# A change to a kernel

A Trainium2 kernel in raw Bass for eight cores. Each change is traced through the code before it is run; then its result is given, and at the end why.

## The inputs

From the reference program:

~~~python
D_MODEL = 1024
BATCH = 8
SEQ = 2048
DEPTH = 1
DEC_BATCH = 128
DEC_SEQ = 4
PAST_LEN = 16384
PAGE_SIZE = 128
MIX_WIDTH = D_MODEL
CONV_CH = MIX_WIDTH // 2
CONV_GROUPS = 8
MLP_CH = MIX_WIDTH - CONV_CH
MLP_HEADS = 8
MLP_HEAD_DIM = MLP_CH // MLP_HEADS
CONV_K = 3
CHUNK = 128
EPS = 1e-6
PROJ_WIDTH = 4 * CONV_CH + 3 * MLP_CH
kernel_name = "hybrid_shortconv_chunkmlp_adaln_step"
def setup_inputs(seed: int = 0) -> dict:
    key = jax.random.key(seed)
    ks = jax.random.split(key, 20)
    f = jnp.float32
    nrm = lambda k, shape: jax.random.normal(k, shape, f)
    inputs = {
        "x_prompt": nrm(ks[0], (BATCH, SEQ, D_MODEL)),
        "x_sample": nrm(ks[1], (DEC_BATCH, DEC_SEQ, D_MODEL)),
        "state_conv": nrm(ks[2], (DEPTH, DEC_BATCH, CONV_K - 1, CONV_CH)),
        "c_prompt": nrm(ks[3], (BATCH, D_MODEL)),
        "c_sample": nrm(ks[4], (DEC_BATCH, D_MODEL)),
        "w_ada": nrm(ks[5], (DEPTH, D_MODEL, 3 * D_MODEL)) * (0.5 * D_MODEL ** -0.5),
        "b_ada": nrm(ks[6], (DEPTH, 3 * D_MODEL)) * 0.02,
        "g_norm": 1.0 + 0.02 * nrm(ks[7], (DEPTH, D_MODEL)),
        "w_in": nrm(ks[8], (DEPTH, D_MODEL, PROJ_WIDTH)) * D_MODEL ** -0.5,
        "conv_w": nrm(ks[9], (DEPTH, CONV_K, CONV_CH)) * CONV_K ** -0.5,
        "g_v": 1.0 + 0.02 * nrm(ks[10], (DEPTH, MLP_CH)),
        "b_v": 0.02 * nrm(ks[11], (DEPTH, MLP_CH)),
        "w_s": nrm(ks[12], (DEPTH, MLP_HEADS, CHUNK, CHUNK)) * CHUNK ** -0.5,
        "b_s": 1.0 + 0.02 * nrm(ks[13], (DEPTH, MLP_HEADS, CHUNK)),
        "w_out": nrm(ks[14], (DEPTH, MIX_WIDTH, D_MODEL)) * MIX_WIDTH ** -0.5,
        "g_final": 1.0 + 0.02 * nrm(ks[15], (D_MODEL,)),
    }
    return inputs
~~~

## The kernel

This version passes the check below. Parts that the changes do not touch are left out, as marked.

~~~python
import numpy as np
import concourse.bass as bass
import concourse.mybir as mybir
from concourse.bass_utils import run_bass_kernel_spmd
F32 = mybir.dt.float32
BF16 = mybir.dt.bfloat16
ALU = mybir.AluOpType
AF = mybir.ActivationFunctionType
EPS = 1e-6
NCORES = 8
D = 1024
SEQ = 2048
NSAMP = 64
NPV = 44
BLOCKS = ((4, False), (4, False), (3, True), (3, False), (2, False))
class Op:
    __slots__ = ("eng", "fn", "deps", "is_dma", "needed", "sem", "val", "prev")
    def __init__(self, eng, fn, is_dma):
        self.eng = eng
        self.fn = fn
        self.is_dma = is_dma
        self.needed = False
# ... lines 23 to 26 left out
class Sched:
    COMPUTE = ("pe", "act", "dve", "pool")
    QUEUES = ("sp", "act", "pool")
    ALL = ("pe", "act", "dve", "pool", "sp")
    def __init__(self, nc, ndma, strict=True):
        self.nc = nc
        self.streams = {e: [] for e in self.ALL}
# ... lines 34 to 36 left out
        self.strict = strict
    def op(self, eng, fn, reads=(), writes=(), dma=False):
        o = Op(eng, fn, dma)
        self.nops = getattr(self, "nops", 0) + 1
        if self.nops > getattr(self, "limit", 10 ** 9):
            return o
        deps = {}
        for r in reads:
            w = self.last_w.get(r)
            if w is not None:
                deps[id(w)] = (w, "raw")
        for wr in writes:
            w = self.last_w.get(wr)
            if w is not None and id(w) not in deps:
                deps[id(w)] = (w, "waw")
            for rd in self.readers.get(wr, ()):
                if id(rd) not in deps:
                    deps[id(rd)] = (rd, "war")
        for d, kind in deps.values():
            if d is o:
                continue
            if (not d.is_dma) and (not dma) and d.eng == eng:
                if eng == "pe":
                    continue
                if kind != "raw" and not self.strict:
                    continue
            o.deps.append(d)
            d.needed = True
        for r in reads:
            self.readers.setdefault(r, []).append(o)
        for wr in writes:
            self.last_w[wr] = o
            self.readers[wr] = []
        self.streams[eng].append(o)
        return o
    def alias(self, new_res, old_res_list):
        rd = []
        for r in old_res_list:
            w = self.last_w.get(r)
            if w is not None:
                rd.append(w)
            rd.extend(self.readers.get(r, ()))
        self.readers.setdefault(new_res, []).extend(rd)
    def emit(self):
        nc = self.nc
        sems = {e: nc.alloc_semaphore(name=f"sem_{e}") for e in self.COMPUTE}
        dsems = {q: [nc.alloc_semaphore(name=f"dsem_{q}_{i}") for i in range(self.ndma[q])]
# ... lines 84 to 125 left out
        with nc.Block() as block:
            @block.tensor
            def _(eng):
                run("pe", eng)
            @block.scalar
            def _(eng):
                run("act", eng)
            @block.vector
            def _(eng):
                run("dve", eng)
# ... lines 136 to 139 left out
            def _(eng):
                run("sp", eng)
                for q in self.QUEUES:
                    last = {}
                    for o in streams[q]:
                        if o.is_dma:
                            last[o.sem.num] = (o.sem, o.val)
                    for sem, val in last.values():
                        eng.wait_ge(sem, val)
        return stats
class Alloc:
# ... lines 151 to 155 left out
    def __call__(self, name, shape, dtype):
        isz = 2 if dtype == BF16 else 4
        size = isz
        for s in shape[1:]:
# ... lines 160 to 169 left out
        self.res = res
def build_nc(limit=None):
    nc = bass.Bass("TRN2", target_bir_lowering=False)
    def din(name, shape):
        return nc.dram_tensor(name, list(shape), F32, kind="ExternalInput").ap()
    def dout(name, shape):
        return nc.dram_tensor(name, list(shape), F32, kind="ExternalOutput").ap()
# ... lines 177 to 184 left out
    pvec = din("pvec", [128, NPV])
    bada_g = din("bada_g", [D])
    g_v = din("g_v", [512])
    b_v = din("b_v", [512])
# ... lines 189 to 197 left out
    S = Sched(nc, ndma={"sp": 8, "act": 1, "pool": 40}, strict=True)
    if limit is not None:
        S.limit = limit
    A = Alloc(nc)
    def op(eng, fn, r=(), w=(), dma=False):
        return S.op(eng, fn, reads=r, writes=w, dma=dma)
    win_bf = A("win_bf", [128, 24, 8, 128], BF16)
    wv_bf = A("wv_bf", [128, 8, 512], BF16)
    wout_bf = A("wout_bf", [128, 2, 8, 512], BF16)
    hT = [A(f"hT{i}", [128, 8, 512], BF16) for i in range(2)]
    NXA = 2
    xa = [A(f"xa{i}", [128, D], F32) for i in range(NXA)]
    xn = [A(f"xn{i}", [128, D], BF16) for i in range(2)]
    junk = A("junk", [128, D], BF16)
    spad = [A(f"spad{j}", [128, 514], F32) for j in range(4)]
    ssamp = [A(f"ssamp{j}", [128, 16, 6], F32) for j in range(4)]
    gv_bc = A("gv_bc", [64, 512], F32)
    bv_bc = A("bv_bc", [64, 512], F32)
    gf_bc = A("gf_bc", [128, D], F32)
    gate_p = A("gate_p", [128, D], F32)
    gate_s = A("gate_s", [64, D], F32)
    bsT = A("bsT", [128, 4, 128], F32)
    bias2 = A("bias2", [128, 4, 128], F32)
    Wt = A("Wt", [128, 8, 128], BF16)
    wsb_f = A("wsb_f", [64, 32], F32)
    Wblk = A("Wblk", [64, 8, 16, 4], BF16)
    ident = A("ident", [128, 128], BF16)
    c_sb = A("c_sb", [128, 136], F32)
    silucT = A("silucT", [128, 8, 17], BF16)
    lgp = A("lgp", [128, 8, 128], BF16)
    lgs = A("lgs", [128, 8, 16, 4], BF16)
    shT = A("shT", [128, 8, 17], F32)
    aT = A("aT", [128, 8, 17], F32)
    pv = A("pv", [128, NPV], F32)
    st_sb = A("st_sb", [128, 4, 16, 2], F32)
    ncp_sb = A("ncp_sb", [128, 4, 2], F32)
    ncs_sb = A("ncs_sb", [128, 4, 16, 2], F32)
    stat = A("stat", [128, 256], F32)
    mhalf = A("mhalf", [128, 4], F32)
    st6 = [A(f"st6_{i}", [128, 6], F32) for i in range(4)]
    ones_bf = A("ones_bf", [128, 64], BF16)
    vn_bf = [A(f"vn_bf{i}", [128, 512], BF16) for i in range(4)]
    vn_s = A("vn_s", [64, 512], BF16)
    vnS = A("vnS", [64, 512], F32)
    yT0_off = (A.off + 63) // 64 * 64
    yT0 = A("yT0", [128, 8, 512], BF16)
    NTMP = 9
    tmpb = [A(f"tmp{i}", [128, 512], F32) for i in range(NTMP)]
    mark = A.off
    wada = [A(f"wada{i}", [128, 8, 512], BF16) for i in range(4)]
    end = A.off
    A.off = mark
    NXC = 3
    NOB = 3
    xc = [A(f"xc{i}", [128, D], F32) for i in range(NXC)]
    ob = [A(f"ob{i}", [128, D], F32) for i in range(NOB)]
    yT1 = A("yT1", [128, 8, 512], BF16)
    assert A.off <= end
    A.off = end
    yT = [yT0, yT1]
    xa += [nc.alloc_sbuf_tensor_at(f"xa{2 + i}", [128, D], F32, offset=yT0_off + 4096 * i) for i in range(2)]
    xa += [nc.alloc_sbuf_tensor_at(f"xa{4 + i}", [128, D], F32, offset=mark + 16384 + 4096 * i) for i in range(4)]
# ... lines 260 to 263 left out
    banks = [Bank(nc.alloc_psum_tensor(f"pb{i}", [128, 512], F32), ("bank", i)) for i in range(8)]
    cnt = {"bank": 0, "tmp": 0, "xa": 0, "xn": 0, "xc": 0, "o": 0, "st6": 0, "stat": 0}
    def nxt(key, n):
        i = cnt[key] % n
        cnt[key] += 1
        return i
    def nbank():
        return banks[nxt("bank", 8)]
    def ntmp():
        i = nxt("tmp", NTMP)
        return tmpb[i], ("tmp", i)
    def nstat():
        i = nxt("stat", 16)
        return stat[:, 16 * i:16 * i + 16], ("stat", i)
    out_res = []
    def load(q, dst, src, res, after=()):
        op(q, lambda e: e.dma_start(out=dst, in_=src), r=list(after), w=[res], dma=True)
    def store(dst, src, r, name):
        op("sp", lambda e: e.dma_start(out=dst, in_=src), r=r, w=[name], dma=True)
        out_res.append(name)
    class Blk:
        pass
    PB = []
    t = 0
    for b, (nt, smp) in enumerate(BLOCKS):
        B = Blk()
        B.i, B.t0, B.nt, B.smp = b, t, nt, smp
        B.NP = nt * 128
        B.N = B.NP + (NSAMP if smp else 0)
        B.tiles = [(i, 128, "p") for i in range(nt)] + ([(nt, NSAMP, "s")] if smp else [])
        B.h = b % 2
        B.y = b % 2
        PB.append(B)
        t += nt
    assert t == SEQ // 128
    load("sp", c_sb[:], cT[:, :], "c_sb")
    load("sp", pv[:], pvec[:, :], "pv")
    def wada_dma(blk, slot, after=()):
        load("pool", wada[slot][:].rearrange("p k c -> p (k c)"), wada_l[blk], ("wada", slot), after)
    def win_dma(i, n=1):
        op("pool", lambda e: e.dma_start(out=win_bf[:, i:i + n, :, :].rearrange("p m k c -> p m (k c)"),
                                         in_=win_l[i:i + n].rearrange("m p f -> p m f")),
           w=[("win", i + d) for d in range(n)], dma=True)
    op("pool", lambda e: e.memset(mhalf[:], -0.5), w=["mhalf"])
    op("act", lambda e: e.activation(out=silucT[:].rearrange("p k j -> p (k j)"), in_=c_sb[:], func=AF.Silu),
       r=["c_sb"], w=["silucT"])
    pst = {}
    def prep_load(B, i, after=(), buf=None, q="sp"):
        ti, P, kind = B.tiles[i]
        src = x_s[0:64, :] if kind == "s" else x_p[(B.t0 + ti) * 128:(B.t0 + ti + 1) * 128, :]
        ra = nxt("xa", NXA) if buf is None else buf
        load(q, xa[ra][0:P, :], src, ("xa", ra), after)
        pst[(B.i, i)] = ra
    def prep_sq(B, i):
        ti, P, kind = B.tiles[i]
        ra = pst[(B.i, i)]
        rn = nxt("xn", 2)
        st, sres = nstat()
        ss, rs = st[0:P, 0:1], st[0:P, 1:2]
        op("act", lambda e: e.activation(out=junk[0:P, :], in_=xa[ra][0:P, :], func=AF.Square, accum_out=ss),
           r=[("xa", ra)], w=[sres, "junk"])
        op("pool", lambda e: e.tensor_scalar(out=rs, in0=ss, scalar1=1.0 / D, scalar2=EPS, op0=ALU.mult, op1=ALU.add),
           r=[sres], w=[sres])
        op("pool", lambda e: e.tensor_tensor(out=rs, in0=rs, in1=mhalf[0:P, 0:1], op=ALU.pow),
           r=[sres, "mhalf"], w=[sres])
        pst[(B.i, i)] = (ra, rn, rs, sres)
    def prep_xn(B, i):
        ti, P, kind = B.tiles[i]
        ra, rn, rs, sres = pst[(B.i, i)]
        op("dve", lambda e: e.tensor_scalar(out=xn[rn][0:P, :], in0=xa[ra][0:P, :], scalar1=rs, scalar2=None,
                                            op0=ALU.mult),
           r=[("xa", ra), sres], w=[("xn", rn)])
        pst[(B.i, i)] = rn
    def prep2(B, i, eng):
        ti, P, kind = B.tiles[i]
        rn = pst[(B.i, i)]
        bk = nbank()
        tv = bk.tb[:].rearrange("p (k t) -> p k t", k=8)
        dst = hT[B.h][:, :, ti * 128:ti * 128 + P]
        def fn(pe):
            for k in range(8):
                ii = pe.transpose(out=tv[:, k, 0:P], in_=xn[rn][0:P, k * 128:(k + 1) * 128], identity=ident[0:P, 0:P])
            return ii
# ... lines 347 to 350 left out
        else:
            op("dve", lambda e: e.tensor_copy(out=dst, in_=tv[:, :, 0:P]), r=[bk.res], w=wr)
    def prep3(B, ks, eng="act"):
        hb = hT[B.h]
        hr = [("hT", B.h, i) for i in range(len(B.tiles))]
        for k in ks:
            hf = k // 4
            rr = hr + [("aT", hf), ("shT", hf)]
            if eng == "act" or (eng == "both" and k % 2 == 1):
                op("act", lambda e, k=k: e.activation(out=hb[:, k, 0:B.NP], in_=hb[:, k, 0:B.NP], func=AF.Identity,
                                                      scale=aT[:, k, 0:1], bias=shT[:, k, 0:1]),
                   r=rr, w=[("hTk", B.h, k)])
            else:
                op("dve", lambda e, k=k: e.tensor_scalar(out=hb[:, k, 0:B.NP], in0=hb[:, k, 0:B.NP],
                                                         scalar1=aT[:, k, 0:1], scalar2=shT[:, k, 0:1],
                                                         op0=ALU.mult, op1=ALU.add),
                   r=rr, w=[("hTk", B.h, k)])
        if B.smp:
            k0, nk = ks[0], len(ks)
            k1 = k0 + nk
            hf = k0 // 4
            tb, tres = ntmp()
            tv = tb[:, 0:nk * 64].rearrange("p (k s i) -> p k s i", k=nk, i=4)
            hv = hb[:, k0:k1, B.NP:B.N].rearrange("p k (s i) -> p k s i", i=4)
            op("dve", lambda e: e.tensor_tensor(out=tv, in0=hv,
                                                in1=aT[:, k0:k1, 1:17].unsqueeze(3).to_broadcast([128, nk, 16, 4]),
                                                op=ALU.mult), r=hr + [("aT", hf)], w=[tres])
            op("dve", lambda e: e.tensor_tensor(out=hv, in0=tv,
                                                in1=shT[:, k0:k1, 1:17].unsqueeze(3).to_broadcast([128, nk, 16, 4]),
                                                op=ALU.add), r=[tres, ("shT", hf)],
               w=[("hTk", B.h, k) for k in range(k0, k1)])
    def ada_half(hf):
        bk = nbank()
        def fn(slot, base):
            def f(pe):
                for c4 in range(4):
                    for k in range(8):
                        ii = pe.matmul(bk.t[:, (base + c4) * 17:(base + c4 + 1) * 17],
                                       lhsT=wada[slot][:, k, c4 * 128:(c4 + 1) * 128],
                                       rhs=silucT[:, k, :], start=(k == 0), stop=(k == 7))
                return ii
            return f
        op("pe", fn(2 * hf, 0), r=[("wada", 2 * hf), "silucT"], w=[bk.res])
        op("pe", fn(2 * hf + 1, 4), r=[("wada", 2 * hf + 1), "silucT", bk.res], w=[bk.res])
        ks = slice(4 * hf, 4 * hf + 4)
        v = bk.t[:, 0:136].rearrange("p (c j) -> p c j", j=17)
        def bc(ap):
            return ap.unsqueeze(2).to_broadcast([128, 4, 17])
        op("dve", lambda e: e.scalar_tensor_tensor(out=aT[:, ks, :], in0=v[:, 0:4, :], scalar=1.0,
                                                   in1=bc(badaT[:, 8 + 4 * hf:12 + 4 * hf]), op0=ALU.add, op1=ALU.add),
           r=[bk.res, "pv"], w=[("aT", hf)])
        op("dve", lambda e: e.tensor_tensor(out=shT[:, ks, :], in0=v[:, 4:8, :],
                                            in1=bc(badaT[:, 4 * hf:4 * hf + 4]), op=ALU.add),
           r=[bk.res, "pv"], w=[("shT", hf)])
        op("dve", lambda e: e.tensor_tensor(out=aT[:, ks, :], in0=aT[:, ks, :], in1=bc(gT[:, ks]), op=ALU.mult),
           r=[("aT", hf), "pv"], w=[("aT", hf)])
    def mm_proj(B, m, parts=((0, 8),)):
        bk = nbank()
        for k0, k1 in parts:
            def fn(pe, k0=k0, k1=k1):
                for k in range(k0, k1):
                    ii = pe.matmul(bk.t[:, 0:B.N], lhsT=win_bf[:, m, k, :], rhs=hT[B.h][:, k, 0:B.N],
                                   start=(k == 0), stop=(k == 7))
                return ii
            op("pe", fn, r=[("win", m)] + [("hTk", B.h, k) for k in range(k0, k1)], w=[bk.res])
        return bk
    def s4(ap):
        return ap.rearrange("p (s i) -> p s i", i=4)
    ga = {}
    def A1(B, j):
        N, NP = B.N, B.NP
        bH = mm_proj(B, 4 * j, ((0, 4), (4, 5), (5, 6), (6, 7), (7, 8)) if j == 0 else ((0, 8),))
        t1, t1r = ntmp()
        op("act", lambda e: e.copy(out=t1[:, 0:N], in_=bH.t[:, 0:N]), r=[bH.res], w=[t1r])
        bC = mm_proj(B, 4 * j + 1)
        if B.i > 0:
            pn = PB[B.i - 1].NP
            op("dve", lambda e: e.tensor_copy(out=spad[j][:, 0:2], in_=spad[j][:, pn:pn + 2]),
               r=[("spadB", j)], w=[("spadH", j)])
        def fs(e):
            ii = e.tensor_tensor(out=spad[j][:, 2:2 + NP], in0=bC.t[:, 0:NP], in1=t1[:, 0:NP], op=ALU.mult)
            if B.smp:
                ii = e.tensor_tensor(out=ssamp[j][:, :, 2:6], in0=s4(bC.t[:, NP:N]), in1=s4(t1[:, NP:N]), op=ALU.mult)
            return ii
        sw = [("spadB", j)] + ([("ssampB", j)] if B.smp else [])
        sr = sw + [("spadH", j)] + (["ssampH"] if B.smp else [])
        op("dve", fs, r=[bC.res, t1r], w=sw)
        c1, c1r = ntmp()
        c2, c2r = ntmp()
        def fc(e):
            ii = e.activation(out=c1[:, 0:NP], in_=spad[j][:, 2:2 + NP], func=AF.Copy, scale=cw(j, 2))
            if B.smp:
                ii = e.activation(out=s4(c1[:, NP:N]), in_=ssamp[j][:, :, 2:6], func=AF.Copy, scale=cw(j, 2))
            return ii
        op("act", fc, r=sw + ["pv"], w=[c1r])
        def tap(e, o, a, tp):
            ii = e.scalar_tensor_tensor(out=o[:, 0:NP], in0=spad[j][:, tp:tp + NP], scalar=cw(j, tp), in1=a[:, 0:NP],
                                        op0=ALU.mult, op1=ALU.add)
            if B.smp:
                ii = e.scalar_tensor_tensor(out=s4(o[:, NP:N]), in0=ssamp[j][:, :, tp:tp + 4], scalar=cw(j, tp),
                                            in1=s4(a[:, NP:N]), op0=ALU.mult, op1=ALU.add)
            return ii
        op("dve", lambda e: tap(e, c2, c1, 1), r=sr + [c1r], w=[c2r])
        op("dve", lambda e: tap(e, c1, c2, 0), r=sr + [c2r], w=[c1r])
        ga[(B.i, j)] = (c1, c1r, c2, c2r)
    def A2(B, j):
        N = B.N
        c1, c1r, c2, c2r = ga[(B.i, j)]
        bB = mm_proj(B, 4 * j + 2)
        op("dve", lambda e: e.tensor_tensor(out=c2[:, 0:N], in0=bB.t[:, 0:N], in1=c1[:, 0:N], op=ALU.mult),
           r=[bB.res, c1r], w=[c2r])
        bZ = mm_proj(B, 4 * j + 3)
        sg, sgr = ntmp()
        op("act", lambda e: e.activation(out=sg[:, 0:N], in_=bZ.t[:, 0:N], func=AF.Silu), r=[bZ.res], w=[sgr])
        op("pool", lambda e: e.tensor_tensor(out=yT[B.y][:, j, 0:N], in0=c2[:, 0:N], in1=sg[:, 0:N], op=ALU.mult),
           r=[c2r, sgr], w=[("yT", B.y, j)])
    def newconv(B):
        if B.smp:
            def fn(e):
                for j in range(4):
                    ii = e.tensor_copy(out=ncs_sb[:, j, :, :], in_=ssamp[j][:, :, 4:6])
                return ii
            op("dve", fn, r=[("ssampB", j) for j in range(4)], w=["ncs_sb"])
            store(ncsT[:, :], ncs_sb[:].rearrange("p j s r -> p (j s r)"), ["ncs_sb"], "out_ncs")
        if B.i == len(PB) - 1:
            def fn(e):
                for j in range(4):
                    ii = e.tensor_copy(out=ncp_sb[:, j, :], in_=spad[j][:, B.NP:B.NP + 2])
                return ii
            op("dve", fn, r=[("spadB", j) for j in range(4)], w=["ncp_sb"])
            store(ncpT[:, :], ncp_sb[:].rearrange("p j r -> p (j r)"), ["ncp_sb"], "out_ncp")
    def V(B):
        for kind in ("p", "s"):
            grp = [(ti, P) for ti, P, kd in B.tiles if kd == kind]
            if grp:
                V_group(B, kind, grp)
    def V_group(B, kind, grp):
        P, n = grp[0][1], len(grp)
        st, sres = nstat()
        mv = st[0:P, 0:8].rearrange("p (t c) -> p t c", c=2)
        rs, nm = st[0:P, 8:8 + n], st[0:P, 12:12 + n]
        bks = []
        for q, (ti, _) in enumerate(grp):
            bk = nbank()
            bks.append(bk)
            def fn(pe, bk=bk, ti=ti):
                for k in range(8):
                    ii = pe.matmul(bk.t[0:P, :], lhsT=hT[B.h][:, k, ti * 128:ti * 128 + P], rhs=wv_bf[:, k, :],
                                   start=(k == 0), stop=(k == 7))
                return ii
            op("pe", fn, r=["wv"] + [("hTk", B.h, k) for k in range(8)], w=[bk.res])
            s6i = nxt("st6", 4)
            s6 = st6[s6i]
            op("dve", lambda e, bk=bk, s6=s6: e.bn_stats(out=s6[0:P, :], in_=bk.t[0:P, :]),
               r=[bk.res], w=[("st6", s6i)])
            op("dve", lambda e, s6=s6, q=q: e.bn_aggr(out=mv[:, q, :], in_=s6[0:P, :]), r=[("st6", s6i)], w=[sres])
        op("dve", lambda e: e.tensor_scalar(out=rs, in0=mv[:, 0:n, 1], scalar1=EPS, scalar2=None, op0=ALU.add),
           r=[sres], w=[sres])
        op("pool", lambda e: e.tensor_tensor(out=rs, in0=rs, in1=mhalf[0:P, 0:n], op=ALU.pow),
           r=[sres, "mhalf"], w=[sres])
        op("dve", lambda e: e.scalar_tensor_tensor(out=nm, in0=mv[:, 0:n, 0], scalar=-1.0, in1=rs,
                                                   op0=ALU.mult, op1=ALU.mult), r=[sres], w=[sres])
        for q, (ti, _) in enumerate(grp):
            bk = bks[q]
            if kind == "p":
                op("act", lambda e, bk=bk, ti=ti, q=q: e.activation(
                    out=vn_bf[ti][:, :], in_=bk.t[:, :], func=AF.Identity, bias=nm[:, q:q + 1], scale=rs[:, q:q + 1]),
                   r=[bk.res, sres], w=[("vn", ti)])
                continue
            vz, vzr = ntmp()
            op("act", lambda e: e.activation(out=vz[0:P, :], in_=bk.t[0:P, :], func=AF.Identity, bias=nm, scale=rs),
               r=[bk.res, sres], w=[vzr])
            op("act", lambda e: e.copy(out=vn_s[:, :], in_=vz[0:P, :]), r=[vzr], w=["vn_s"])
            op("pool", lambda e: e.tensor_tensor(out=vnS[:, :], in0=vz[0:P, :], in1=gv_bc[:, :], op=ALU.mult),
               r=[vzr, "gv_bc"], w=["vnS"])
            op("pool", lambda e: e.tensor_tensor(out=vnS[:, :], in0=vnS[:, :], in1=bv_bc[:, :], op=ALU.add),
               r=["vnS", "bv_bc"], w=["vnS"])
            store(nvs[:, :], vnS[:, :], ["vnS"], "out_nvs")
    def GB(B, j):
        N, NP = B.N, B.NP
        bU = mm_proj(B, 16 + 2 * j)
        bZ = mm_proj(B, 17 + 2 * j)
        sg, sgr = ntmp()
        tU, tUr = ntmp()
        mb, mbr = ntmp()
        op("act", lambda e: e.activation(out=sg[:, 0:N], in_=bZ.t[:, 0:N], func=AF.Silu), r=[bZ.res], w=[sgr])
        op("dve", lambda e: e.tensor_tensor(out=tU[:, 0:N], in0=bU.t[:, 0:N], in1=sg[:, 0:N], op=ALU.mult),
           r=[bU.res, sgr], w=[tUr])
        bM = nbank()
        def fn(pe):
            for i, P, kind in B.tiles:
                for half in range(2):
                    h = 2 * j + half
                    if kind == "p":
                        ii = pe.matmul(bM.t[64 * half:64 * half + 64, i * 128:(i + 1) * 128],
                                       lhsT=vn_bf[i][:, h * 64:(h + 1) * 64], rhs=Wt[:, h, :], start=True, stop=True)
                    else:
                        ii = pe.matmul(bM.t[64 * half:64 * half + 64, NP:N], lhsT=vn_s[:, h * 64:(h + 1) * 64],
                                       rhs=Wblk[:, h, :, :], start=True, stop=True)
            return ii
        rr = [("vn", i) for i, P, kind in B.tiles if kind == "p"] + ["Wt"] + (["vn_s", "Wblk"] if B.smp else [])
        op("pe", fn, r=rr, w=[bM.res])
        def fm(e):
            ii = e.scalar_tensor_tensor(out=mb[:, 0:NP].rearrange("p (i t) -> p i t", t=128),
                                        in0=bM.t[:, 0:NP].rearrange("p (i t) -> p i t", t=128), scalar=gvT(j),
                                        in1=bias2[:, j, :].unsqueeze(1).to_broadcast([128, B.nt, 128]),
                                        op0=ALU.mult, op1=ALU.add)
            if B.smp:
                ii = e.scalar_tensor_tensor(out=s4(mb[:, NP:N]), in0=s4(bM.t[:, NP:N]), scalar=gvT(j),
                                            in1=bias2[:, j, 0:4].unsqueeze(1).to_broadcast([128, 16, 4]),
                                            op0=ALU.mult, op1=ALU.add)
            return ii
        op("dve", fm, r=[bM.res, "pv", "bias2"], w=[mbr])
        op("pool", lambda e: e.tensor_tensor(out=yT[B.y][:, 4 + j, 0:N], in0=tU[:, 0:N], in1=mb[:, 0:N], op=ALU.mult),
           r=[tUr, mbr], w=[("yT", B.y, 4 + j)])
    cst = {}
    def C_load(B, i, spare=None):
        ti, P, kind = B.tiles[i]
        src = x_s[0:64, :] if kind == "s" else x_p[(B.t0 + ti) * 128:(B.t0 + ti + 1) * 128, :]
        if spare is None:
            rc = nxt("xc", NXC)
            xt, xr = xc[rc], ("xc", rc)
        else:
            xt, xr = xa[spare], ("xa", spare)
        load("sp", xt[0:P, :], src, xr)
        cst[(B.i, i)] = [(xt, xr)]
    def C_mm(B, i, k0, k1):
        ti, P, kind = B.tiles[i]
        if k0 == 0:
            cst[(B.i, i)] += [nbank(), nbank()]
        b0, b1 = cst[(B.i, i)][1:3]
        def fn(pe):
            for k in range(k0, k1):
                for n, bk in ((0, b0), (1, b1)):
                    ii = pe.matmul(bk.t[0:P, :], lhsT=yT[B.y][:, k, ti * 128:ti * 128 + P], rhs=wout_bf[:, n, k, :],
                                   start=(k == 0), stop=(k == 7))
            return ii
        op("pe", fn, r=[("yT", B.y, k) for k in range(k0, k1)] + [("wout", 0), ("wout", 1)], w=[b0.res, b1.res])
    def C_s1(B, i):
        ti, P, kind = B.tiles[i]
        (xt, xr), b0, b1 = cst[(B.i, i)]
        g = gate_s if kind == "s" else gate_p
        gr = [("gate_" + kind, n) for n in range(2)]
        ro = nxt("o", NOB)
        o, ores = ob[ro], ("o", ro)
        st, sres = nstat()
        def fn(e):
            e.tensor_tensor(out=o[0:P, 0:512], in0=b0.t[0:P, :], in1=g[0:P, 0:512], op=ALU.mult)
            return e.tensor_tensor(out=o[0:P, 512:1024], in0=b1.t[0:P, :], in1=g[0:P, 512:1024], op=ALU.mult)
        op("dve", fn, r=[b0.res, b1.res] + gr, w=[ores])
        op("dve", lambda e: e.tensor_tensor(out=o[0:P, :], in0=o[0:P, :], in1=xt[0:P, :], op=ALU.add),
           r=[ores, xr], w=[ores])
        op("act", lambda e: e.activation(out=junk[0:P, :], in_=o[0:P, :], func=AF.Square, accum_out=st[0:P, 0:1]),
           r=[ores], w=[sres, "junk"])
        cst[(B.i, i)] = (o, ores, st, sres)
    def C_s2(B, i):
        ti, P, kind = B.tiles[i]
        o, ores, st, sres = cst[(B.i, i)]
        ss, rs = st[0:P, 0:1], st[0:P, 1:2]
        op("dve", lambda e: e.tensor_scalar(out=rs, in0=ss, scalar1=1.0 / D, scalar2=EPS, op0=ALU.mult, op1=ALU.add),
           r=[sres], w=[sres])
        op("pool", lambda e: e.tensor_tensor(out=rs, in0=rs, in1=mhalf[0:P, 0:1], op=ALU.pow),
           r=[sres, "mhalf"], w=[sres])
    def C_s3(B, i):
        ti, P, kind = B.tiles[i]
        o, ores, st, sres = cst[(B.i, i)]
        rs = st[0:P, 1:2]
        dst = y_s[0:64, :] if kind == "s" else y_p[(B.t0 + ti) * 128:(B.t0 + ti + 1) * 128, :]
        op("dve", lambda e: e.scalar_tensor_tensor(out=o[0:P, :], in0=o[0:P, :], scalar=rs, in1=gf_bc[0:P, :],
                                                   op0=ALU.mult, op1=ALU.mult),
           r=[ores, sres, "gf_bc"], w=[ores])
        store(dst, o[0:P, :], [ores], ("out_y", B.i, i))
    def gate_ada():
        for kind, lhs, g, P in (("p", lgp[:], gate_p, 128), ("s", lgs[:].rearrange("p k s i -> p k (s i)"), gate_s, 64)):
            for n in range(2):
                bk = nbank()
                def fn(pe, bk=bk, n=n, lhs=lhs, P=P):
                    for k in range(8):
                        ii = pe.matmul(bk.t[0:P, :], lhsT=lhs[:, k, :], rhs=wada[n][:, k, :],
                                       start=(k == 0), stop=(k == 7))
                    return ii
                op("pe", fn, r=[("wada", n), "lg" + kind], w=[bk.res])
                op("dve", lambda e, bk=bk, n=n, g=g, P=P: e.tensor_tensor(
                    out=g[0:P, n * 512:(n + 1) * 512], in0=bk.t[0:P, :], in1=g[0:P, n * 512:(n + 1) * 512], op=ALU.add),
                   r=[bk.res, "bg_" + kind], w=[("gate_" + kind, n)])
    def wblk_ops():
        op("pool", lambda e: e.tensor_copy(out=Wblk[:], in_=wsb_f[:].rearrange("p (h i) -> p h i", i=4)
                                           .unsqueeze(2).to_broadcast([64, 8, 16, 4])),
           r=["wsb"], w=["Wblk"])
        op("pool", lambda e: e.affine_select(out=Wblk[:], in_=Wblk[:], compare_op=ALU.is_ge, fill=0.0, base=0,
                                             pattern=[[0, 8], [4, 16], [1, 4]], channel_multiplier=-1),
           r=["Wblk"], w=["Wblk"])
        op("pool", lambda e: e.affine_select(out=Wblk[:], in_=Wblk[:], compare_op=ALU.is_ge, fill=0.0, base=0,
                                             pattern=[[0, 8], [-4, 16], [0, 4]], channel_multiplier=1),
           r=["Wblk"], w=["Wblk"])
    def wt_ops():
        op("pool", lambda e: e.affine_select(out=Wt[:], in_=Wt[:], compare_op=ALU.is_ge, fill=0.0, base=0,
                                             pattern=[[0, 8], [1, 128]], channel_multiplier=-1),
           r=["Wt"], w=["Wt"])
    def bias2_ops():
        bk = nbank()
        def fn(pe):
            for h in range(8):
                ii = pe.matmul(bk.t[64 * (h % 2):64 * (h % 2) + 64, (h // 2) * 128:(h // 2 + 1) * 128],
                               lhsT=ones_bf[:, 0:64], rhs=Wt[:, h, :], start=True, stop=True)
            return ii
        op("pe", fn, r=["Wt", "ones_bf"], w=[bk.res])
        def fd(e):
            for jj in range(4):
                ii = e.scalar_tensor_tensor(out=bias2[:, jj, :], in0=bk.t[:, jj * 128:(jj + 1) * 128],
                                            scalar=bvT(jj), in1=bsT[:, jj, :], op0=ALU.mult, op1=ALU.add)
            return ii
        op("dve", fd, r=[bk.res, "pv", ("bsT", 0), ("bsT", 1)], w=["bias2"])
    B0, B1 = PB[0], PB[1]
    for i in range(4):
        prep_load(B0, i, buf=i, q="pool")
    op("pool", lambda e: e.memset(mhalf[:], -0.5), w=["mhalf"])
    cnt["xa"] = 0
    load("sp", st_sb[:].rearrange("p j s r -> p (j s r)"), stT[:, :], "st_sb")
    load("sp", wsb_f[:], wsB[:, :], "wsb")
    wada_dma(2, 0)
    wada_dma(0, 1)
# ... lines 673 to 678 left out
    for i in range(4):
        prep_sq(B0, i)
        prep_xn(B0, i)
        if i > 0:
            prep2(B0, i - 1, "dve" if i % 2 else "act")
    prep2(B0, 3, "act")
    for i in range(0, 4):
        win_dma(i)
    for i in range(4, 8, 2):
        win_dma(i, 2)
    load("pool", Wt[:].rearrange("p h t -> p (h t)"), wsT[:, :], "Wt")
    for i in range(8, 12, 2):
        win_dma(i, 2)
    for j in range(4):
        op("pool", lambda e, j=j: e.memset(spad[j][:, 0:2], 0.0), w=[("spadH", j)])
    op("pool", lambda e: e.memset(ones_bf[:], 1.0), w=["ones_bf"])
    def fh(e):
        for j in range(4):
            ii = e.tensor_copy(out=ssamp[j][:, :, 0:2], in_=st_sb[:, j, :, :])
        return ii
    op("dve", fh, r=["st_sb"], w=["ssampH"])
    op("dve", lambda e: e.tensor_copy(out=lgp[:], in_=silucT[:, :, 0:1].to_broadcast([128, 8, 128])),
       r=["silucT"], w=["lgp"])
    op("dve", lambda e: e.tensor_copy(out=lgs[:], in_=silucT[:, :, 1:17].unsqueeze(3).to_broadcast([128, 8, 16, 4])),
       r=["silucT"], w=["lgs"])
    ada_half(0)
    prep3(B0, range(0, 4), "both")
    ada_half(1)
    prep3(B0, range(4, 8), "both")
    for i in range(4):
        S.alias(("xa", 4 + i), [("wada", 2 + i // 2)])
    load("pool", wv_bf[:].rearrange("p k c -> p (k c)"), wv_l[:, :], "wv")
    prep_load(B1, 0, buf=4, q="pool")
    prep_load(B1, 1, buf=5, q="pool")
    for i in range(12, 16, 2):
        win_dma(i, 2)
    prep_load(B1, 2, buf=6, q="pool")
    win_dma(16, 2)
    prep_load(B1, 3, buf=7, q="pool")
    for i in range(18, 24, 2):
        win_dma(i, 2)
    for n in range(2):
        load("pool", wout_bf[:, n, :, :].rearrange("p k c -> p (k c)"), wout_l[n], ("wout", n))
    wada_dma(4, 0)
    wada_dma(5, 1)
    for i in range(2):
        prep_load(PB[2], i, q="pool")
    for k in range(8):
        S.alias(("yT", 0, k), [("xa", 2), ("xa", 3)])
    def late_loads_1(g):
        for half in range(2):
            load("sp", bsT[64 * half:64 * half + 64, :, :].rearrange("p j t -> p (j t)"),
                 bs_l[half].partition_broadcast(64), ("bsT", half), g)
    def late_loads_2(g):
        load("sp", gate_p[:], bada_g.partition_broadcast(128), "bg_p", g)
        load("sp", gate_s[:], bada_g.partition_broadcast(64), "bg_s", g)
        load("sp", gf_bc[:], g_final.partition_broadcast(128), "gf_bc", g)
        load("sp", gv_bc[:], g_v.partition_broadcast(64), "gv_bc", g)
        load("sp", bv_bc[:], b_v.partition_broadcast(64), "bv_bc", g)
    nb = len(PB)
    cq = []
    def C_step(B, i, nload=None):
        C_mm(B, i, 0, 8)
        C_s1(B, i)
        cq.append((B, i))
        if nload is not None:
            C_load(*nload)
        if len(cq) >= 3:
            C_s3(*cq.pop(0))
        if len(cq) >= 2:
            C_s2(*cq[-2])
    def nxp(f, i, *a):
        if NX is not None and i < len(NX.tiles):
            f(NX, i, *a)
    for b in range(nb):
        B = PB[b]
        NX = PB[b + 1] if b + 1 < nb else None
        PV = PB[b - 1] if b > 0 else None
        N2 = PB[b + 2] if b + 2 < nb else None
        npv = len(PV.tiles) if PV is not None else 0
        last = NX is None
        late = b < 2
        for j in range(4):
            if not late:
                nxp(prep_xn, j)
                if j < 2:
                    nxp(prep_load, j + 2)
            A1(B, j)
            if not late:
                nxp(prep_sq, j + 1)
            elif j == 3:
                nxp(prep_xn, 0)
                if b == 1:
                    nxp(prep_load, 2)
                nxp(prep_sq, 1)
            if j < 2 and cq:
                C_s3(*cq.pop(0))
                if cq:
                    C_s2(*cq[0])
            A2(B, j)
            if not late:
                nxp(prep2, j, "act")
            if b == 0 and j == 0:
                late_loads_1([("spadB", 0)])
            if b == 1 and j == 0:
                wblk_ops()
            if b == 0 and j == 1:
                wt_ops()
            if j == 2:
                V(B)
                if b == 0:
                    bias2_ops()
                if late:
                    nxp(prep_sq, 0)
            if late and j == 3:
                nxp(prep2, 0, "act")
                nxp(prep_xn, 1)
                if b == 1:
                    nxp(prep_load, 3)
        newconv(B)
        if b == 1:
            gate_ada()
            for q in range(NXC):
                S.alias(("xc", q), [("wada", 0), ("wada", 1), ("wada", 2), ("xa", 4), ("xa", 5)])
            for q in range(NOB):
                S.alias(("o", q), [("wada", 0), ("wada", 1), ("wada", 2), ("xa", 4), ("xa", 5)])
        if not late and N2 is not None:
            for i in range(2):
                prep_load(N2, i)
        for i in range(min(2, npv)):
            C_load(PV, i)
        if last:
            for i in range(len(B.tiles)):
                C_load(B, i, i)
        for j in range(4):
            if not late and not last:
                prep3(NX, [2 * j, 2 * j + 1])
            if late and j < 2:
                nxp(prep_sq, 2 + j)
            if late and j == 2:
                nxp(prep2, 3, "act")
                prep3(NX, range(0, 4), "both")
            if late and j == 3:
                prep3(NX, range(4, 8), "both")
            GB(B, j)
            if late and j < 2:
                nxp(prep2, 1 + j, "act")
                nxp(prep_xn, 2 + j)
                if b == 1:
                    prep_load(N2, j)
            if j < npv and not (last and j == npv - 1):
                C_step(PV, j, (PV, j + 2) if j + 2 < npv else None)
            if j == 3 and N2 is not None and b > 0:
                prep_sq(N2, 0)
            if last and j >= 2 and cq:
                C_s3(*cq.pop(0))
                if cq:
                    C_s2(*cq[0])
        if b == 0:
            for k in range(8):
                S.alias(("yT", 1, k), [("wada", 3), ("xa", 6), ("xa", 7)])
            late_loads_2([("win", 22)])
        if last:
            C_mm(PV, npv - 1, 0, 8)
            C_s1(PV, npv - 1)
            C_mm(B, 0, 0, 8)
            C_s1(B, 0)
            C_s2(PV, npv - 1)
            C_s3(PV, npv - 1)
            C_mm(B, 1, 0, 8)
            C_s2(B, 0)
            C_s1(B, 1)
            C_s3(B, 0)
            C_s2(B, 1)
            C_s3(B, 1)
    op("sp", lambda e: e.nop(), r=out_res)
    stats = S.emit()
    return nc, stats
_CACHE = {}
def kernel(x_prompt, x_sample, state_conv, c_prompt, c_sample, w_ada, b_ada, g_norm, w_in, conv_w,
           g_v, b_v, w_s, b_s, w_out, g_final):
    if "nc" not in _CACHE:
        _CACHE["nc"] = build_nc()[0]
    nc = _CACHE["nc"]
# ... lines 863 to 874 left out
    shared = {
# ... lines 876 to 879 left out
        "pvec": f(np.concatenate([cols(g_norm), cols(b_ada[0:2048]),
                                  conv_w.reshape(3, 4, 128).transpose(2, 1, 0).reshape(128, 12),
                                  cols(g_v), cols(b_v)], axis=1)),
        "bada_g": f(b_ada[2048:3072]), "g_v": g_v, "b_v": b_v,
        "wsT": f(w_s.transpose(2, 0, 1).reshape(128, 1024)),
        "wsB": f(np.tile(ws0.transpose(2, 0, 1).reshape(4, 32), (16, 1))),
# ... lines 886 to 889 left out
    for i in range(NCORES):
        m = dict(shared)
        q = slice(16 * i, 16 * i + 16)
        m["x_p"] = x_prompt[i]
        m["x_s"] = f(x_sample[q].reshape(NSAMP, D))
# ... lines 895 to 898 left out
    res = run_bass_kernel_spmd(nc, in_maps, core_ids=list(range(NCORES)))
    rs = res.results
    y_prompt = np.stack([rs[i]["y_p"] for i in range(NCORES)], axis=0)
    y_sample = np.concatenate([rs[i]["y_s"].reshape(16, 4, D) for i in range(NCORES)], axis=0)
    new_conv_prompt = np.stack([rs[i]["ncpT"].reshape(128, 4, 2).transpose(2, 1, 0).reshape(2, 512)
                                for i in range(NCORES)], axis=0)[None]
    new_conv_sample = np.concatenate([rs[i]["ncsT"].reshape(128, 4, 16, 2).transpose(2, 3, 1, 0).reshape(16, 2, 512)
                                      for i in range(NCORES)], axis=0)[None]
    new_v_sample = np.concatenate([rs[i]["nvs"].reshape(16, 4, 512) for i in range(NCORES)], axis=0)[None]
    return (y_prompt.astype(np.float32), y_sample.astype(np.float32), new_conv_prompt.astype(np.float32),
            new_conv_sample.astype(np.float32), new_v_sample.astype(np.float32))
~~~

## The check

Each version is built for the chip and then run in the instruction-level simulator with its race detector on. The run must end, and the outputs must be finite and agree with the reference within bounds. A version can fail by a data race, a semaphore race, a deadlock, NaN or inf, wrong values, a read of memory that it has not written, or a refusal by the build. The simulator fills memory that was never written with NaN and refuses most reads of bytes that still belong to an earlier tile.

## Change 1, to the kernel above

~~~diff
--- before.py
+++ after.py
@@ -215,7 +215,7 @@
     bv_bc = A("bv_bc", [64, 512], F32)
     gf_bc = A("gf_bc", [128, D], F32)
     gate_p = A("gate_p", [128, D], F32)
-    gate_s = A("gate_s", [64, D], F32)
+    gate_s = A("gate_s", [128, D], F32)
     bsT = A("bsT", [128, 4, 128], F32)
     bias2 = A("bias2", [128, 4, 128], F32)
     Wt = A("Wt", [128, 8, 128], BF16)
@@ -224,8 +224,7 @@
     ident = A("ident", [128, 128], BF16)
     c_sb = A("c_sb", [128, 136], F32)
     silucT = A("silucT", [128, 8, 17], BF16)
-    lgp = A("lgp", [128, 8, 128], BF16)
-    lgs = A("lgs", [128, 8, 16, 4], BF16)
+    lgx = A("lgx", [128, 8, 128], BF16)
     shT = A("shT", [128, 8, 17], F32)
     aT = A("aT", [128, 8, 17], F32)
     pv = A("pv", [128, NPV], F32)
@@ -566,73 +565,81 @@
     cst = {}
     def C_load(B, i, spare=None):
         ti, P, kind = B.tiles[i]
+        R = slice(64, 128) if kind == "s" else slice(0, 128)
         src = x_s[0:64, :] if kind == "s" else x_p[(B.t0 + ti) * 128:(B.t0 + ti + 1) * 128, :]
         if spare is None:
             rc = nxt("xc", NXC)
             xt, xr = xc[rc], ("xc", rc)
         else:
             xt, xr = xa[spare], ("xa", spare)
-        load("sp", xt[0:P, :], src, xr)
+        load("sp", xt[R, :], src, xr)
         cst[(B.i, i)] = [(xt, xr)]
     def C_mm(B, i, k0, k1):
         ti, P, kind = B.tiles[i]
+        R = slice(64, 128) if kind == "s" else slice(0, 128)
         if k0 == 0:
             cst[(B.i, i)] += [nbank(), nbank()]
         b0, b1 = cst[(B.i, i)][1:3]
         def fn(pe):
             for k in range(k0, k1):
                 for n, bk in ((0, b0), (1, b1)):
-                    ii = pe.matmul(bk.t[0:P, :], lhsT=yT[B.y][:, k, ti * 128:ti * 128 + P], rhs=wout_bf[:, n, k, :],
+                    ii = pe.matmul(bk.t[R, :], lhsT=yT[B.y][:, k, ti * 128:ti * 128 + P], rhs=wout_bf[:, n, k, :],
                                    start=(k == 0), stop=(k == 7))
             return ii
         op("pe", fn, r=[("yT", B.y, k) for k in range(k0, k1)] + [("wout", 0), ("wout", 1)], w=[b0.res, b1.res])
     def C_s1(B, i):
         ti, P, kind = B.tiles[i]
+        R = slice(64, 128) if kind == "s" else slice(0, 128)
         (xt, xr), b0, b1 = cst[(B.i, i)]
         g = gate_s if kind == "s" else gate_p
-        gr = [("gate_" + kind, n) for n in range(2)]
+        gr = [("gate_" + kind, n) for n in range(2)] + [("gate_h", n) for n in range(2)]
         ro = nxt("o", NOB)
         o, ores = ob[ro], ("o", ro)
         st, sres = nstat()
         def fn(e):
-            e.tensor_tensor(out=o[0:P, 0:512], in0=b0.t[0:P, :], in1=g[0:P, 0:512], op=ALU.mult)
-            return e.tensor_tensor(out=o[0:P, 512:1024], in0=b1.t[0:P, :], in1=g[0:P, 512:1024], op=ALU.mult)
+            e.tensor_tensor(out=o[R, 0:512], in0=b0.t[R, :], in1=g[R, 0:512], op=ALU.mult)
+            return e.tensor_tensor(out=o[R, 512:1024], in0=b1.t[R, :], in1=g[R, 512:1024], op=ALU.mult)
         op("dve", fn, r=[b0.res, b1.res] + gr, w=[ores])
-        op("dve", lambda e: e.tensor_tensor(out=o[0:P, :], in0=o[0:P, :], in1=xt[0:P, :], op=ALU.add),
+        op("dve", lambda e: e.tensor_tensor(out=o[R, :], in0=o[R, :], in1=xt[R, :], op=ALU.add),
            r=[ores, xr], w=[ores])
-        op("act", lambda e: e.activation(out=junk[0:P, :], in_=o[0:P, :], func=AF.Square, accum_out=st[0:P, 0:1]),
+        op("act", lambda e: e.activation(out=junk[R, :], in_=o[R, :], func=AF.Square, accum_out=st[R, 0:1]),
            r=[ores], w=[sres, "junk"])
         cst[(B.i, i)] = (o, ores, st, sres)
     def C_s2(B, i):
         ti, P, kind = B.tiles[i]
+        R = slice(64, 128) if kind == "s" else slice(0, 128)
         o, ores, st, sres = cst[(B.i, i)]
-        ss, rs = st[0:P, 0:1], st[0:P, 1:2]
+        ss, rs = st[R, 0:1], st[R, 1:2]
         op("dve", lambda e: e.tensor_scalar(out=rs, in0=ss, scalar1=1.0 / D, scalar2=EPS, op0=ALU.mult, op1=ALU.add),
            r=[sres], w=[sres])
-        op("pool", lambda e: e.tensor_tensor(out=rs, in0=rs, in1=mhalf[0:P, 0:1], op=ALU.pow),
+        op("pool", lambda e: e.tensor_tensor(out=rs, in0=rs, in1=mhalf[R, 0:1], op=ALU.pow),
            r=[sres, "mhalf"], w=[sres])
     def C_s3(B, i):
         ti, P, kind = B.tiles[i]
+        R = slice(64, 128) if kind == "s" else slice(0, 128)
         o, ores, st, sres = cst[(B.i, i)]
-        rs = st[0:P, 1:2]
+        rs = st[R, 1:2]
         dst = y_s[0:64, :] if kind == "s" else y_p[(B.t0 + ti) * 128:(B.t0 + ti + 1) * 128, :]
-        op("dve", lambda e: e.scalar_tensor_tensor(out=o[0:P, :], in0=o[0:P, :], scalar=rs, in1=gf_bc[0:P, :],
+        op("dve", lambda e: e.scalar_tensor_tensor(out=o[R, :], in0=o[R, :], scalar=rs, in1=gf_bc[R, :],
                                                    op0=ALU.mult, op1=ALU.mult),
            r=[ores, sres, "gf_bc"], w=[ores])
-        store(dst, o[0:P, :], [ores], ("out_y", B.i, i))
+        store(dst, o[R, :], [ores], ("out_y", B.i, i))
     def gate_ada():
-        for kind, lhs, g, P in (("p", lgp[:], gate_p, 128), ("s", lgs[:].rearrange("p k s i -> p k (s i)"), gate_s, 64)):
-            for n in range(2):
-                bk = nbank()
-                def fn(pe, bk=bk, n=n, lhs=lhs, P=P):
-                    for k in range(8):
-                        ii = pe.matmul(bk.t[0:P, :], lhsT=lhs[:, k, :], rhs=wada[n][:, k, :],
-                                       start=(k == 0), stop=(k == 7))
-                    return ii
-                op("pe", fn, r=[("wada", n), "lg" + kind], w=[bk.res])
-                op("dve", lambda e, bk=bk, n=n, g=g, P=P: e.tensor_tensor(
-                    out=g[0:P, n * 512:(n + 1) * 512], in0=bk.t[0:P, :], in1=g[0:P, n * 512:(n + 1) * 512], op=ALU.add),
-                   r=[bk.res, "bg_" + kind], w=[("gate_" + kind, n)])
+        for n in range(2):
+            bk = nbank()
+            sl = slice(n * 512, (n + 1) * 512)
+            def fn(pe, bk=bk, n=n):
+                for k in range(8):
+                    ii = pe.matmul(bk.t[:, :], lhsT=lgx[:, k, :], rhs=wada[n][:, k, :],
+                                   start=(k == 0), stop=(k == 7))
+                return ii
+            op("pe", fn, r=[("wada", n), "lgx"], w=[bk.res])
+            def fd(e, bk=bk, sl=sl):
+                e.tensor_tensor(out=gate_s[64:128, sl], in0=bk.t[64:128, :], in1=gate_p[64:128, sl], op=ALU.add)
+                return e.tensor_tensor(out=gate_p[0:64, sl], in0=bk.t[0:64, :], in1=gate_p[0:64, sl], op=ALU.add)
+            op("dve", fd, r=[bk.res, "bg_p"], w=[("gate_s", n), ("gate_h", n)])
+            op("sp", lambda e, sl=sl: e.dma_start(out=gate_p[64:128, sl], in_=gate_p[0:64, sl]),
+               r=[("gate_h", n), ("gate_s", n)], w=[("gate_p", n)], dma=True)
     def wblk_ops():
         op("pool", lambda e: e.tensor_copy(out=Wblk[:], in_=wsb_f[:].rearrange("p (h i) -> p h i", i=4)
                                            .unsqueeze(2).to_broadcast([64, 8, 16, 4])),
@@ -697,10 +704,11 @@
             ii = e.tensor_copy(out=ssamp[j][:, :, 0:2], in_=st_sb[:, j, :, :])
         return ii
     op("dve", fh, r=["st_sb"], w=["ssampH"])
-    op("dve", lambda e: e.tensor_copy(out=lgp[:], in_=silucT[:, :, 0:1].to_broadcast([128, 8, 128])),
-       r=["silucT"], w=["lgp"])
-    op("dve", lambda e: e.tensor_copy(out=lgs[:], in_=silucT[:, :, 1:17].unsqueeze(3).to_broadcast([128, 8, 16, 4])),
-       r=["silucT"], w=["lgs"])
+    def fl(e):
+        e.tensor_copy(out=lgx[:, :, 0:64], in_=silucT[:, :, 0:1].to_broadcast([128, 8, 64]))
+        return e.tensor_copy(out=lgx[:, :, 64:128].rearrange("p k (s i) -> p k s i", i=4),
+                             in_=silucT[:, :, 1:17].unsqueeze(3).to_broadcast([128, 8, 16, 4]))
+    op("dve", fl, r=["silucT"], w=["lgx"])
     ada_half(0)
     prep3(B0, range(0, 4), "both")
     ada_half(1)
@@ -731,7 +739,6 @@
                  bs_l[half].partition_broadcast(64), ("bsT", half), g)
     def late_loads_2(g):
         load("sp", gate_p[:], bada_g.partition_broadcast(128), "bg_p", g)
-        load("sp", gate_s[:], bada_g.partition_broadcast(64), "bg_s", g)
         load("sp", gf_bc[:], g_final.partition_broadcast(128), "gf_bc", g)
         load("sp", gv_bc[:], g_v.partition_broadcast(64), "gv_bc", g)
         load("sp", bv_bc[:], b_v.partition_broadcast(64), "bv_bc", g)
@@ -758,19 +765,27 @@
         npv = len(PV.tiles) if PV is not None else 0
         last = NX is None
         late = b < 2
+        def first_c():
+            for i in range(min(NXC, npv)):
+                C_load(PV, i)
+        if last:
+            for i in range(len(B.tiles)):
+                C_load(B, i, i)
         for j in range(4):
             if not late:
-                nxp(prep_xn, j)
                 if j < 2:
                     nxp(prep_load, j + 2)
+            if late and j == 3:
+                nxp(prep_sq, 1)
             A1(B, j)
             if not late:
                 nxp(prep_sq, j + 1)
             elif j == 3:
-                nxp(prep_xn, 0)
+                nxp(prep2, 0, "act")
+                nxp(prep_xn, 1)
                 if b == 1:
-                    nxp(prep_load, 2)
-                nxp(prep_sq, 1)
+                    nxp(prep_load, 3)
+                nxp(prep_sq, 2)
             if j < 2 and cq:
                 C_s3(*cq.pop(0))
                 if cq:
@@ -778,73 +793,73 @@
             A2(B, j)
             if not late:
                 nxp(prep2, j, "act")
+                nxp(prep_xn, j + 1)
             if b == 0 and j == 0:
                 late_loads_1([("spadB", 0)])
             if b == 1 and j == 0:
                 wblk_ops()
             if b == 0 and j == 1:
                 wt_ops()
-            if j == 2:
+            if j == 2 and b > 1:
+                first_c()
+            if late and j == 2:
+                nxp(prep_sq, 0)
+            if j == (1 if last else 2):
                 V(B)
                 if b == 0:
                     bias2_ops()
-                if late:
-                    nxp(prep_sq, 0)
+            if late and j == 2:
+                nxp(prep_xn, 0)
+                if b == 1:
+                    nxp(prep_load, 2)
             if late and j == 3:
-                nxp(prep2, 0, "act")
-                nxp(prep_xn, 1)
-                if b == 1:
-                    nxp(prep_load, 3)
-        newconv(B)
+                nxp(prep2, 1, "act")
+                nxp(prep_xn, 2)
+        if not late and N2 is not None:
+            for i in range(2):
+                prep_load(N2, i)
         if b == 1:
             gate_ada()
             for q in range(NXC):
                 S.alias(("xc", q), [("wada", 0), ("wada", 1), ("wada", 2), ("xa", 4), ("xa", 5)])
             for q in range(NOB):
                 S.alias(("o", q), [("wada", 0), ("wada", 1), ("wada", 2), ("xa", 4), ("xa", 5)])
-        if not late and N2 is not None:
-            for i in range(2):
-                prep_load(N2, i)
-        for i in range(min(2, npv)):
-            C_load(PV, i)
-        if last:
-            for i in range(len(B.tiles)):
-                C_load(B, i, i)
+            first_c()
+        newconv(B)
         for j in range(4):
             if not late and not last:
                 prep3(NX, [2 * j, 2 * j + 1])
-            if late and j < 2:
-                nxp(prep_sq, 2 + j)
-            if late and j == 2:
-                nxp(prep2, 3, "act")
-                prep3(NX, range(0, 4), "both")
-            if late and j == 3:
-                prep3(NX, range(4, 8), "both")
+            if late and j == 0:
+                nxp(prep_sq, 3)
+            if late and j >= 2:
+                prep3(NX, range(4 * j - 8, 4 * j - 4), "both")
             GB(B, j)
             if late and j < 2:
-                nxp(prep2, 1 + j, "act")
-                nxp(prep_xn, 2 + j)
+                nxp(prep2, 2 + j, "act")
+                if j == 0:
+                    nxp(prep_xn, 3)
                 if b == 1:
                     prep_load(N2, j)
             if j < npv and not (last and j == npv - 1):
-                C_step(PV, j, (PV, j + 2) if j + 2 < npv else None)
+                C_step(PV, j, (PV, j + NXC) if j + NXC < npv else None)
+            if j == 2 and N2 is not None and b > 0:
+                prep_sq(N2, 0)
             if j == 3 and N2 is not None and b > 0:
-                prep_sq(N2, 0)
-            if last and j >= 2 and cq:
-                C_s3(*cq.pop(0))
-                if cq:
-                    C_s2(*cq[0])
+                prep_xn(N2, 0)
         if b == 0:
             for k in range(8):
                 S.alias(("yT", 1, k), [("wada", 3), ("xa", 6), ("xa", 7)])
             late_loads_2([("win", 22)])
         if last:
-            C_mm(PV, npv - 1, 0, 8)
-            C_s1(PV, npv - 1)
+            C_s3(PV, 0)
+            C_s2(PV, 1)
+            C_mm(PV, 2, 0, 8)
+            C_s3(PV, 1)
+            C_s1(PV, 2)
             C_mm(B, 0, 0, 8)
             C_s1(B, 0)
-            C_s2(PV, npv - 1)
-            C_s3(PV, npv - 1)
+            C_s2(PV, 2)
+            C_s3(PV, 2)
             C_mm(B, 1, 0, 8)
             C_s2(B, 0)
             C_s1(B, 1)
~~~

### Trace

1. Hunks in order.
- `gate_s` is declared [128, D] F32; `lgp` and `lgs` are replaced by `lgx` [128,8,128] BF16.
- `C_load` to `C_s3`: the sample tile moves to partitions 64:128 of `xt`, the banks, `o`, `st`, `junk`, `mhalf`, `gf_bc`; `gr` gains `("gate_h", n)`.
- `gate_ada`: one matmul group per n, two DVE adds in `fd`, an SP DMA from `gate_p[0:64, sl]` to `gate_p[64:128, sl]`.
- `fl` writes `lgx`; the load `bg_s` goes.
- Main loop: `prep_*` calls, `first_c` (three `xc` loads), the last block's `C_load` into `xa[0]`, `xa[1]`, `V`, `newconv` and the tail all move. This touches the rings `xa` (2), `xn` (2), `xc` (3), `o` (3), `stat` (16), `bank` (8).
- `emit`, `run`, `__call__` and part of `prep2` are left out. Ordering is judged from `op` only, which in strict mode records RAW, WAW and WAR by name.

2. Is the gate written before it is read? `lgx` columns 0:64 hold the prompt vector and 64:128 the 16×4 samples, so bank rows match. `gate_p` holds the bias on all 128 partitions from `late_loads_2` at the end of b=0, and `fd` reads `"bg_p"`. The two instructions in `fd` touch `gate_p[64:128]` (read) and `gate_p[0:64]` (in place), which are disjoint. The DMA overwrites `gate_p[64:128, sl]` and reads `r=[("gate_h", n), ("gate_s", n)]`, both written by `fd`. The earlier `bg_p` load is ordered through `fd`. n=0 and n=1 use separate columns. Prompt `C_s1` reads `gate_p` and `gate_h`; sample `C_s1` reads only `gate_s[64:128]`, which `fd` wrote.

3. Are the operands at partition 64 legal? The matmul output `bk.t[64:128, :]` has M=64. The Trainium skill, "TensorE: Matmul & The Clock Gate", takes the column tile from the output's start partition and allows 0/32/64/96. `start=(k == 0)` opens each bank's group. Every DVE instruction has at most one PSUM input, and all its inputs start at the same partition. The Pool `pow` reads and writes the same partitions of `rs`. `mhalf` and `gf_bc` are written on 128 partitions. Bytes per partition shrink: `gate_s` stays 4096, and 2048+1024 becomes 2048.

4. The `xn` ring. After block 0, `cnt["xn"]`=4.
- b=0 (B1): j=2 sq0→slot 0, xn0; j=3 sq1→1, `prep2(0)`, xn1, sq2→0, `prep2(1)`, xn2; GB0 sq3→1, `prep2(2)`, xn3; GB1 `prep2(3)`. Each overwrite follows the transpose of the tile before it in that slot.
- b=1 (B2, four tiles with the sample) has the same order, ending at count 12. Then sq(B3,0)→0 at GB2 and xn at GB3.
- b=2: j=0 sq1→1, `prep2(0)`, xn1; j=1 sq2→0, `prep2(1)`, xn2; j=2 `prep2(2)`; sq(B4,0)→1 at GB2.
- b=3: sq1→0, `prep2(0)`, xn1, `prep2(1)`.
`prep_sq` only picks the slot, so picking it before `prep2` writes nothing. `pst` passes ra, tuple, rn in the right order for every tile.

5. The `xa` ring. B2 tiles 0, 1 are preloaded into slots 0, 1.
- b=1: load(B2,2)→0 directly after xn0; load(B2,3)→1 after xn1; load(B3,0)→0 at GB0, after xn2 (end of j=3); load(B3,1)→1 at GB1, after xn3 (GB0).
- b=2: j=0 load(B3,2)→0, after xn(B3,0) at b=1 GB3. j=1 asks for tile 3, which `nxp` skips. Then (B4,0)→1 and (B4,1)→0, after xn1 (j=0) and xn2 (j=1).
- b=3: no load, since B4 has two tiles.
- b=4: `C_load(B, i, i)` overwrites `xa[0]`, `xa[1]`; their last readers are xn(B4,1) at b=3 j=0 and xn(B4,0) at b=2 GB3.
No slot is reloaded ahead of its readers in trace order, and the WAR edge holds the DMA.

6. `hT`. `prep2(NX)` writes `hT[NX.h]` under names that are left out. Its earliest new position is b=1 j=3 or b=2 j=0, on PE behind the last matmuls that read that buffer in the block before. The Trainium skill, "PSUM — Partial Sum Buffer", states that matmuls start and complete in program order. The copy waits on `bk.res` from the transposes, so it follows those reads. `prep3` covers 0:4 at j=2 and 4:8 at j=3, after `prep2(3)` at GB1.

7. The `xc` ring.
- b=1: `first_c` comes after the aliases. B0 tiles 0–2 take slots 0,1,2; tile 3 takes slot 0 inside `C_step`, after `C_s1(B0,0)`.
- b=2: 1,2,0, then tile 3→1. Slot 0 was last read by `C_s1(B0,3)` at b=1 GB3.
- b=3: 2,0,1, then the sample tile→2 on rows 64:128.
- b=4: 0,1,2, with no fourth load.
Does `first_c` overwrite `cst` entries still queued? It sets keys of PV, while `cq` holds tiles of the block before, drained at j=0,1.

8. `cq` and the tail. Four steps give s2(0); s3(0), s2(1); s3(1), s2(2), leaving [2,3]. At the next block, j=0 runs s3(2), s2(3) and j=1 runs s3(3). At b=4, npv=3, so `C_step` runs j=0,1 and gives s2(PV,0). The tail adds s3(0), s2(1), s3(1), then s1, s2, s3 for tile 2: each once. The `o` ring: twelve earlier tiles, so PV0→0, PV1→1, PV2→2, B4,0→0 after `C_s3(PV, 0)`, B4,1→1 after `C_s3(PV, 1)`. B2's sample tile takes `o[2]`, whose earlier user (B2,0) got s3 in step j=2. Banks in the tail: `C_s1` reads each pair before the ring returns.

9. Is a `stat` slot reused while live? Allocation numbers: B0 0–3; b=0 sq(B1,0) 4, V 5, sq 6,7,8. b=1 sq0 9, V 10, sq 11,12,13, s1 14,15, C2 16, sq(B3,0) 17, C3 18. C2 and C3 finish at b=2 j=0,1, when the count is 20 and 21. sq(B3,0) is consumed at 18. Later blocks allocate fewer. The longest span is about five of sixteen slots.

10. `V` and `newconv`. `V` at j=1 of the last block needs `hTk` of B4, written at b=3, and rewrites `vn` after GB of b=3. At b=2, `V` follows `A2` directly, with three prompt banks read before the sample bank is taken. `newconv` reads `spadB`/`ssampB` after the j loop; `gate_ada` and loads were put ahead of it. The `tmp` allocation order is unchanged.

11. Can the SP queue stall? The gate DMAs wait on `fd`, which needs `wada` (Pool queue), `lgx` and the earlier `bg_p`. Every edge in `op` points to an earlier traced op, and each stream keeps trace order, so no cycle arises from these edges. SP sees one DMA more in total (two added, one removed).

12. Weighing. No step found a fault. The riskiest new access is the DMA into `gate_p[64:128, sl]` over bytes that `fd` reads under the name `"bg_p"`; `r=[("gate_h", n), ("gate_s", n)]` closes it, and `gr` orders the later readers. The remaining risk lies in how the builder treats the SBUF-to-SBUF DMA and the partition-64 operands, and in unseen `emit`. The version should pass.

Verdict before the run: it passes the check (chance of passing: 85 in 100).

### Result

The version failed with a data race.

~~~text
RaceCondition: Serialization hazard (Pool instruction with Q7 core 0 reading SBUF partitions 64-79 then Pool instruction with Q7 core 4 reading SBUF partitions 64-79): the earlier instruction is Pool instruction #136 and engine Pool is only synchronized with Pool instructions through #135 when the current instruction issues; two Q7 cores both reading, or both writing, the same 16 SBUF partitions at the same time can corrupt data and hang the Pool engine (seen on trn2 hardware). Make the Pool engine wait for the earlier instruction's completion before it issues the current one.
Earlier instruction:
I-3606 :  PL TensorTensor out=[dt.float32@stat_81_set+16401:[[256, 64], [1, 1]]] in=[dt.float32@stat_81_set+16401:[[256, 64], [1, 1]], dt.float32@mhalf_82_set+256:[[4, 64], [1, 1]]] op=AluOpType.pow  update:S[sem_pool]++1
Current instruction:
I-3610 :  PL TensorTensor out=[dt.bfloat16@yT0_94_set:[[4096, 128], [1, 256]]] in=[dt.float32@tmp0_95_set:[[512, 128], [1, 256]], dt.float32@tmp1_96_set:[[512, 128], [1, 256]]] op=AluOpType.mult  update:S[sem_pool]++1
~~~

## Trying a fix

The earlier instruction, #136, is the `pow` of `C_s2` for the sample tile: `stat` offset 16401 is 64·256+17, partition 64, slot 1, column 1, and `mhalf` offset 256 is 64·4. Pool cores count from the operand's start, so core 0 reads partitions 64-79. The current one is `A2(B4, 0)`'s product into `yT0`: 128 partitions, 256 columns, core 4 on 64-79. In block 4, `C_s2(*cq[0])` precedes that `A2`. The product reads `c2r` and `sgr`, never `sres`, so Pool has synchronized only through #135. The changed line with `in1=mhalf[R, 0:1]` set it off. A repair must give each core its own partitions against neighbours on both sides; starting the `pow` at partition 0 does. Its rows 0:64 need defined input. Other printed Pool operands start at 0.

~~~diff
--- before.py
+++ after.py
@@ -610,8 +610,11 @@
         R = slice(64, 128) if kind == "s" else slice(0, 128)
         o, ores, st, sres = cst[(B.i, i)]
-        ss, rs = st[R, 0:1], st[R, 1:2]
-        op("dve", lambda e: e.tensor_scalar(out=rs, in0=ss, scalar1=1.0 / D, scalar2=EPS, op0=ALU.mult, op1=ALU.add),
-           r=[sres], w=[sres])
-        op("pool", lambda e: e.tensor_tensor(out=rs, in0=rs, in1=mhalf[R, 0:1], op=ALU.pow),
+        ss, rs, rf = st[R, 0:1], st[R, 1:2], st[:, 1:2]
+        def fn(e):
+            if kind == "s":
+                e.memset(st[0:64, 1:2], 1.0)
+            return e.tensor_scalar(out=rs, in0=ss, scalar1=1.0 / D, scalar2=EPS, op0=ALU.mult, op1=ALU.add)
+        op("dve", fn, r=[sres], w=[sres])
+        op("pool", lambda e: e.tensor_tensor(out=rf, in0=rf, in1=mhalf[:, 0:1], op=ALU.pow),
            r=[sres, "mhalf"], w=[sres])
     def C_s3(B, i):
~~~

With the `pow` on all 128 partitions from 0, core 0 stays on 0-15 and core 4 on 64-79, as in the products around it. The memset gives rows 0:64 the value 1.0; `sres` orders it after the slot's earlier users and before the `pow`. Its partitions are disjoint from those of the `tensor_scalar` in the same DVE op. No buffer or ring count changes. What remains is a fault that this race hid, late in the last block. Chance of passing: 88 in 100.

The patched version passed the check.

The run confirms that starting the `pow` at partition 0 ends the race, though not on a chip, where it was not run. The patch cures the fault, adds no wait and keeps the rest of the change. The try said that a repair "must give each core its own partitions", which is too strong: Pool waits that order the `pow` against its neighbours on both sides would also keep two cores apart, and the message itself asks for a wait. It gives up only a sample `pow` on 64 partitions. The memset was not tested alone: allocation 17, `prep_sq` of B3's first tile, had already written rows 0:64 of slot 1, so defined input was there without it.

## Why change 1 failed

The deciding rule comes from the message: two Q7 cores must not read, or write, the same 16 SBUF partitions unsynchronized. `op` records a dependency only through a shared name, so two Pool instructions without one stay unordered unless a chain of waits through other operations orders them. In the passing kernel every printed Pool compute operand started at partition 0, that of this `pow` through `0:P`, which kept each core on its own partitions.

The message says that this can corrupt data and hang the Pool engine on trn2; this kernel was not run on a chip.

The trace in hindsight. Step 3 went wrong: "The Pool `pow` reads and writes the same partitions of `rs`." That is true, but it tests the instruction only against itself. It left out which Q7 core serves those partitions, and no step looked at the next Pool instruction.

The printed code showed the setup. This `pow` became the one printed Pool compute instruction starting at partition 64. Step 8 placed s2(3) at j=0 of the next block, where `A2` follows with a 128-partition Pool multiply. The Trainium skill's page "GPSIMD Engine Reference" warns that consecutive Pool instructions are no barrier between cores.

Step 12 named the `gate_p` DMA as riskiest; it stands unchanged in the patched version. Step 10's "At b=2, `V` follows `A2` directly" is inexact: the transpose `prep2` of B3 tile 2 and `first_c` are traced between them, which does no harm. Step 6's "Its earliest new position is b=1 j=3 or b=2 j=0" is inexact too: the diff also moves `prep2` of B1's first tile ahead of `A2` at b=0 j=3, which is harmless because no block has read `hT[1]` by then.

To carry over. When a change moves a Pool compute instruction's operands to another start partition, look at the neighbouring Pool compute instructions. If both read, or both write, the same SBUF partitions from different starts, so that different cores serve them, and no wait or explicit drain orders the two, directly or through other engines, two Q7 cores can be on the same 16 partitions at once.
